# Reordered attention and output-projection work on the tensor engine: score matmuls split around the transposes, conv halves of the projection started earlier, PSUM banks reassigned

A Trainium2 kernel in raw Bass, reviewed for correctness before it was run.

## The reference

~~~python
import jax, jax.numpy as jnp
from jax import lax
import numpy as np
D_MODEL = 1024
BATCH = 1
SEQ = 512
DEPTH = 1
DEC_BATCH = 1
DEC_SEQ = 2048
PAST_LEN = 128
HEAD_DIM = 64
N_HEADS = 8
N_KV_HEADS = 2
ATTN_W = N_HEADS * HEAD_DIM
KV_W = N_KV_HEADS * HEAD_DIM
CONV_W = D_MODEL - ATTN_W
CONV_GROUPS = 8
CONV_K = 31
WINDOW = 128
BLOCK = 128
D_FF = 2816
FFN_CONV_K = 3
IN_W = ATTN_W + 2 * KV_W + 2 * CONV_W
NEG_INF = -1e30
kernel_name = "hymba_swa_conformer_convffn_encoder"
def _rms(x, g, eps=1e-6):
    xf = x.astype(jnp.float32)
    y = xf * lax.rsqrt(jnp.mean(xf * xf, axis=-1, keepdims=True) + eps)
    return (y * g.astype(jnp.float32)).astype(x.dtype)
def _layernorm(x, g, b, eps=1e-5):
    xf = x.astype(jnp.float32)
    mu = jnp.mean(xf, axis=-1, keepdims=True)
    var = jnp.mean(jnp.square(xf - mu), axis=-1, keepdims=True)
    y = (xf - mu) * lax.rsqrt(var + eps)
    return (y * g.astype(jnp.float32) + b.astype(jnp.float32)).astype(x.dtype)
def _dwconv(x, w, b):
    K, C = w.shape
    y = lax.conv_general_dilated(
        x, w[:, None, :].astype(x.dtype), window_strides=(1,),
        padding=[(K // 2, K // 2)], dimension_numbers=("NWC", "WIO", "NWC"),
        feature_group_count=C)
    return y + b.astype(x.dtype)
def _alibi_slopes(n):
    return jnp.asarray(np.array([2.0 ** (-8.0 * (h + 1) / n) for h in range(n)], dtype=np.float32))
def _window_attention(q, k, v, sink):
    B, T, H, hd = q.shape
    KVH = k.shape[2]
    G = H // KVH
    nb = T // BLOCK
    qb = q.reshape(B, nb, BLOCK, KVH, G, hd).astype(jnp.float32)
    def band(t):
        tb = t.reshape(B, nb, BLOCK, KVH, hd)
        tp = jnp.pad(tb, ((0, 0), (1, 1), (0, 0), (0, 0), (0, 0)))
        return jnp.concatenate([tp[:, :-2], tp[:, 1:-1], tp[:, 2:]], axis=2)
    kb = band(k).astype(jnp.float32)
    vb = band(v)
    s = jnp.einsum("bnqkgd,bnskd->bnkgqs", qb, kb) * (hd ** -0.5)
    blk = jnp.arange(nb)[:, None]
    qpos = blk * BLOCK + jnp.arange(BLOCK)[None, :]
    kpos = (blk - 1) * BLOCK + jnp.arange(3 * BLOCK)[None, :]
    dist = jnp.abs(qpos[:, :, None] - kpos[:, None, :])
    valid = (dist <= WINDOW) & (kpos[:, None, :] >= 0) & (kpos[:, None, :] < T)
    slopes = _alibi_slopes(H).reshape(KVH, G)
    bias = -slopes[None, :, :, None, None] * dist[:, None, None].astype(jnp.float32)
    s = jnp.where(valid[:, None, None], s + bias[None], NEG_INF)
    sink_col = jnp.broadcast_to(sink.astype(jnp.float32).reshape(1, 1, KVH, G, 1, 1), s.shape[:-1] + (1,))
    p = jax.nn.softmax(jnp.concatenate([s, sink_col], axis=-1), axis=-1)[..., :-1]
    o = jnp.einsum("bnkgqs,bnskd->bnqkgd", p.astype(v.dtype), vb)
    return o.reshape(B, T, H * hd)
def _layer(x, norm1_g, w_in, q_norm_g, k_norm_g, attn_sink, conv_dw_w, conv_dw_b,
           conv_ln_g, conv_ln_b, w_out, norm2_g, ffn_w_gate, ffn_w_up, ffn_dw_w,
           ffn_dw_b, ffn_w_down):
    B, T, _ = x.shape
    h = _rms(x, norm1_g)
    proj = h @ w_in
    q, k, v, c = jnp.split(proj, [ATTN_W, ATTN_W + KV_W, ATTN_W + 2 * KV_W], axis=-1)
    q = _rms(q.reshape(B, T, N_HEADS, HEAD_DIM), q_norm_g)
    k = _rms(k.reshape(B, T, N_KV_HEADS, HEAD_DIM), k_norm_g)
    v = v.reshape(B, T, N_KV_HEADS, HEAD_DIM)
    attn = _window_attention(q, k, v, attn_sink)
    a, gate = jnp.split(c, 2, axis=-1)
    u = a * jax.nn.sigmoid(gate)
    u = _dwconv(u, conv_dw_w, conv_dw_b)
    u = jax.nn.silu(_layernorm(u, conv_ln_g, conv_ln_b))
    x = x + jnp.concatenate([attn, u], axis=-1) @ w_out
    h2 = _rms(x, norm2_g)
    g = jax.nn.silu(_dwconv(h2 @ ffn_w_gate, ffn_dw_w, ffn_dw_b))
    x = x + (g * (h2 @ ffn_w_up)) @ ffn_w_down
    return x
def _trunk(x, norm1_g, w_in, q_norm_g, k_norm_g, attn_sink, conv_dw_w, conv_dw_b,
           conv_ln_g, conv_ln_b, w_out, norm2_g, ffn_w_gate, ffn_w_up, ffn_dw_w,
           ffn_dw_b, ffn_w_down):
    for l in range(DEPTH):
        x = _layer(x, norm1_g[l], w_in[l], q_norm_g[l], k_norm_g[l], attn_sink[l],
                   conv_dw_w[l], conv_dw_b[l], conv_ln_g[l], conv_ln_b[l], w_out[l],
                   norm2_g[l], ffn_w_gate[l], ffn_w_up[l], ffn_dw_w[l], ffn_dw_b[l],
                   ffn_w_down[l])
    return x
def setup_inputs(seed: int = 0) -> dict:
    key = jax.random.key(seed)
    ks = jax.random.split(key, 20)
    f32 = jnp.float32
    nrm = lambda k, shape, s: jax.random.normal(k, shape, dtype=f32) * s
    L = DEPTH
    return {
        "x_prompt": nrm(ks[0], (BATCH, SEQ, D_MODEL), 1.0),
        "x_sample": nrm(ks[1], (DEC_BATCH, DEC_SEQ, D_MODEL), 1.0),
        "norm1_g": 1.0 + nrm(ks[2], (L, D_MODEL), 0.02),
        "w_in": nrm(ks[3], (L, D_MODEL, IN_W), D_MODEL ** -0.5),
        "q_norm_g": 1.0 + nrm(ks[4], (L, HEAD_DIM), 0.02),
        "k_norm_g": 1.0 + nrm(ks[5], (L, HEAD_DIM), 0.02),
        "attn_sink": nrm(ks[6], (L, N_HEADS), 0.5),
        "conv_dw_w": nrm(ks[7], (L, CONV_K, CONV_W), CONV_K ** -0.5),
        "conv_dw_b": nrm(ks[8], (L, CONV_W), 0.02),
        "conv_ln_g": 1.0 + nrm(ks[9], (L, CONV_W), 0.02),
        "conv_ln_b": nrm(ks[10], (L, CONV_W), 0.02),
        "w_out": nrm(ks[11], (L, D_MODEL, D_MODEL), D_MODEL ** -0.5),
        "norm2_g": 1.0 + nrm(ks[12], (L, D_MODEL), 0.02),
        "ffn_w_gate": nrm(ks[13], (L, D_MODEL, D_FF), D_MODEL ** -0.5),
        "ffn_w_up": nrm(ks[14], (L, D_MODEL, D_FF), D_MODEL ** -0.5),
        "ffn_dw_w": nrm(ks[15], (L, FFN_CONV_K, D_FF), FFN_CONV_K ** -0.5),
        "ffn_dw_b": nrm(ks[16], (L, D_FF), 0.02),
        "ffn_w_down": nrm(ks[17], (L, D_FF, D_MODEL), D_FF ** -0.5),
    }
def reference(x_prompt, x_sample, norm1_g, w_in, q_norm_g, k_norm_g, attn_sink, conv_dw_w,
              conv_dw_b, conv_ln_g, conv_ln_b, w_out, norm2_g, ffn_w_gate, ffn_w_up,
              ffn_dw_w, ffn_dw_b, ffn_w_down):
    y_prompt = _trunk(x_prompt, norm1_g, w_in, q_norm_g, k_norm_g, attn_sink, conv_dw_w,
                      conv_dw_b, conv_ln_g, conv_ln_b, w_out, norm2_g, ffn_w_gate, ffn_w_up,
                      ffn_dw_w, ffn_dw_b, ffn_w_down)
    y_sample = _trunk(x_sample, norm1_g, w_in, q_norm_g, k_norm_g, attn_sink, conv_dw_w,
                      conv_dw_b, conv_ln_g, conv_ln_b, w_out, norm2_g, ffn_w_gate, ffn_w_up,
                      ffn_dw_w, ffn_dw_b, ffn_w_down)
    return (y_prompt, y_sample)
_drawn_inputs = setup_inputs
def setup_inputs(seed=0):
    import zlib
    import numpy as np
    out = dict(_drawn_inputs(seed))
    spreads = {}
    factors = {'norm1_g': 5.109,
     'q_norm_g': 8.0,
     'k_norm_g': 8.0,
     'attn_sink': 4.739,
     'conv_dw_b': 11.722,
     'conv_ln_g': 19.151,
     'conv_ln_b': 17.843,
     'norm2_g': 4.075,
     'ffn_dw_b': 5.963}
    for name, (base, spread) in spreads.items():
        noise = np.random.default_rng([zlib.crc32(name.encode()), seed]).standard_normal(out[name].shape)
        drawn = base * np.exp(spread * noise) if base else spread * noise
        out[name] = __import__('jax').numpy.asarray(drawn.astype(out[name].dtype))
    for name, factor in factors.items():
        out[name] = (out[name] * factor).astype(out[name].dtype)
    return out
~~~

## The kernel before

This version passed the check below.

Parts that the change does not touch are left out, as marked.

~~~python
from contextlib import ExitStack
import numpy as np
import concourse.bass as bass
from concourse import mybir
F32 = mybir.dt.float32
F32R = mybir.dt.float32r
ALU = mybir.AluOpType
ACT = mybir.ActivationFunctionType
P = 128
D_MODEL = 1024
PROMPT, SAMPLE = 512, 2048
TOKENS = PROMPT + SAMPLE
HEADS, KV_HEADS, HEAD_DIM = 8, 2, 64
GROUP = HEADS // KV_HEADS
ATTN_W = HEADS * HEAD_DIM
KV_W = KV_HEADS * HEAD_DIM
CONV_W = D_MODEL - ATTN_W
TAPS = 31
HALO = TAPS // 2
WINDOW = 128
D_FF = 2816
FFN_TAPS = 3
KT = D_MODEL // P
CT = CONV_W // P
FT = D_FF // P
AT = ATTN_W // P
TA = 256
STEPS = TOKENS // TA
PROJ = 2 * CT + 2 + AT
NORMED = 1 + AT
F_V, F_G = NORMED, NORMED + 1
SLOTS = 5
NORM_ROWS = NORMED * KV_HEADS
C_PICK = 2 * P
C_SPREAD = C_PICK + 2 * NORM_ROWS - KV_HEADS
C_BIAS = C_SPREAD + NORMED * P
TB = 512
CHUNKS = TOKENS // TB
BLOCKS = TB // P
UNITS = BLOCKS * KV_HEADS
BAND = 3 * P
CONV_UNITS = CHUNKS * CT
PAIR_OPS = 2 * TAPS
CONV_OPS = CONV_UNITS * TAPS
SQUARE_AFTER = (4, 5, 7, 8, 10)
GLU_AFTER = (0,)
CONV_A = (0, 0, 39, 39, 40, 50, 48, 47, 47, 43)
CONV_B_UNITS = ((5, 5, 5, 5, 5, 5, 5, 5), (8, 7, 5, 5, 5, 5, 6, 7), (8, 7, 6, 6, 6, 6, 7, 8),
                (8, 8, 7, 7, 6, 6, 6, 6), (0,) * 8)
CONV_B_OUT = (3, 3, 5, 1, 6, 0, 4, 3)
CONV_B_CHUNKS = 3
OUT_BANKS = (6, 4, 5, 7, 4, 5, 7, 6)
PROMPT_U = PROMPT + 2 * HALO
U_COLS = PROMPT_U + SAMPLE + 2 * HALO
TC = 428
WINDOWS = 6
OUT_COLS = TC * WINDOWS
PAD_COLS = OUT_COLS + 2
PAD_SPANS = ((0, 1), (1 + PROMPT, 1), (2 + TOKENS, PAD_COLS - TOKENS - 2))
ZERO_STORES = 4 + 2 * len(PAD_SPANS)
TH = TC + 2
W_PIECE = 8
DOWN_PIECES = -(-FT // W_PIECE)
TILES_F = 2 * FT
TILES_D = KT * DOWN_PIECES
TILES_W = TILES_F + TILES_D
RING = 4
NEG = -1e30
PARAM_SPLIT = [("g1", KT), ("g2", KT), ("conv_w", CT * TAPS), ("conv_b", CT), ("ln_g", CT), ("ln_b", CT),
               ("ffn_w", FT * FFN_TAPS), ("ffn_b", FT), ("q_g", 1), ("k_g", 1), ("sink", HEADS)]
PARAM_AT = {}
PARAM_COLS = 0
for _name, _n in PARAM_SPLIT:
    PARAM_AT[_name] = PARAM_COLS
    PARAM_COLS += _n
def padded(c):
    return 1 + TB * c + (1 if TB * c >= PROMPT else 0)
def u_window(c):
    return 0 if c == 0 else PROMPT_U + TB * (c - 1)
def u_column(t):
    return HALO + TA * t if TA * t < PROMPT else PROMPT_U + HALO + TA * t - PROMPT
def unit_last_op(unit):
    return PAIR_OPS * (unit // 2) + PAIR_OPS - 2 + unit % 2
def encoder_layer(nc, x, x_tok, w_in, w_out, w_ffn, w_down, params, consts, y):
    with ExitStack() as ctx:
        def dram(name, shape):
            return nc.dram_tensor(name, shape, F32, kind="Internal").ap()
# ... lines 88 to 94 left out
        def sb(name, shape, dt=F32):
            return ctx.enter_context(nc.sbuf_tensor(name, shape, dt))
        def pair(name, shape, dt=F32):
            return [sb(f"{name}{i}", shape, dt) for i in range(2)]
        def sem(name):
            return ctx.enter_context(nc.semaphore(name))
        bank = [ctx.enter_context(nc.psum_tensor(f"bank{i}", [P, 512], F32)) for i in range(8)]
        par = sb("par", [P, PARAM_COLS])
        ones = sb("ones", [P, P])
        pick = sb("pick", [P, 2 * NORM_ROWS - KV_HEADS])
        ident = sb("ident", [P, P])
        eps = sb("eps", [P, 2])
# ... lines 107 to 109 left out
        t_rs = pair("t_rs", [P, TA // P])
        mx, m4, nm4, es4, rs4, ee4, dn4, ri4 = (pair(name, [P, GROUP]) for name in (
            "row_max", "shift", "neg_shift", "sink_shifted", "row_sum", "sink_exp", "denom", "inv_denom"))
        base0 = -(-nc.sbuf_base // 32) * 32
        tile_b = 4 * P * KT
        R_QK = KT * tile_b
        R_LO = PROJ * tile_b
        R_LO2 = R_LO + KT * tile_b
        R_H1 = 2 * PROJ * tile_b
        R_SM = R_H1 + 2 * 4 * KT * TA
        R_QN = R_SM + 8 * 4 * TA + 4 * NORMED * P
        R_CV = R_QN + NORMED * 4 * TA
        conv_b = -(-4 * (TB + 2 * HALO) // 32) * 32 + 4 * TB
        R_PR = R_CV + 4 * conv_b
# ... lines 124 to 151 left out
        wo_lo, = run(R_LO, ("wo_lo", [P, KT, KT, P], F32R))
        s0, s1, pt0, pt1 = run(R_QK, ("S0", [P, GROUP, BAND], F32), ("S1", [P, GROUP, BAND], F32),
                               ("PT0", [P, 3, TB], F32), ("PT1", [P, 3, TB], F32))
        S, PT = [s0, s1], [pt0, pt1]
# ... lines 156 to 277 left out
        block = ctx.enter_context(nc.Block())
        def kts(c, n):
            first = n == 0 and c in (0, 1)
            last = n == BLOCKS - 1 and c in (0, CHUNKS - 1)
            return [k for k in range(3) if not (k == 0 and first) and not (k == 2 and last)]
        def band_blocks(c):
            return (1 if c in (0, 1) else 0), BLOCKS + 2 - (1 if c in (0, CHUNKS - 1) else 0)
        def unit_of(U):
            c, u = divmod(U, UNITS)
            n, g = divmod(u, KV_HEADS)
# ... lines 288 to 295 left out
        def _(sp):
# ... lines 297 to 304 left out
            def store_qk(t, m):
                M = NORMED * t + m
# ... lines 307 to 312 left out
            def load_qk(c):
                if c > 0:
                    sp.wait_ge(s_qk, GROUP * UNITS * c)
                else:
                    for m in range(NORMED):
# ... lines 318 to 360 left out
            for d in (x2_d, h2_d):
                dv = d.rearrange("k p n -> p k n")
                for a, n in PAD_SPANS:
                    sp.dma_start(dv[:, :, a:a + n], zeros[:, 0:KT * n].rearrange("p (k n) -> p k n", k=KT),
                                 allow_slow_non_contiguous=True).then_inc(s_zst, 16)
            for t in range(STEPS):
                if 1 <= t and t + 1 < STEPS:
# ... lines 368 to 398 left out
            for c in range(CHUNKS):
# ... lines 400 to 403 left out
                else:
# ... lines 405 to 412 left out
                    for n in range(2):
                        sp.dma_start(wraw[n][:], w_ffn[n]).then_inc(s_rw[n], 16)
                sp.wait_ge(s_x2, KT * (c + 1))
                sp.dma_start(x2_d.rearrange("k p n -> p k n")[:, :, padded(c):padded(c) + TB], xb[:]) \
                  .then_inc(s_x2st, 16)
# ... lines 418 to 475 left out
        def _(act):
# ... lines 477 to 494 left out
            def qk_square(t, m):
                M = NORMED * t + m
# ... lines 497 to 533 left out
            def ln_swish(c):
                act.wait_ge(s_l["scaled"], c + 1)
                for j in range(CT):
                    nc.scalar.activation(cc[:, j, :], cc[:, j, :], ACT.Silu, bias=col("ln_b", j),
                                         scale=col("ln_g", j)).then_inc(s_l["swish"], 1)
            def ln_high(c, j):
                act.wait_ge(s_l["swish"], CT * c + j + 1)
                if c > 0:
# ... lines 542 to 561 left out
            for t in range(STEPS):
                last = t == STEPS - 1
                for m in range(len(SQUARE_AFTER) if t == 0 else 0, NORMED):
                    qk_square(t, m)
                act.wait_ge(s_pj, PROJ * t + F_V + 1)
# ... lines 567 to 577 left out
                for j in range(CT):
# ... lines 579 to 582 left out
                    nc.scalar.activation(sig[j % 2][:], proj_bank(n), ACT.Sigmoid).then_inc(s_sig, 1)
                    if last and j == 1:
                        ln_mean(0)
                    if last and j == 2:
                        ln_squares(0, 0)
                    if last and j == 3:
                        ln_squares(0, 1)
                    if not last and j == 0:
                        h_high(t + 1)
                if t + 2 < STEPS:
                    token_squares(t + 2)
            def exps(U):
                act.wait_ge(s_nm, U + 1)
                if U >= 2:
                    act.wait_ge(s_dn, U - 1)
                ks = unit_of(U)[3]
                for t in range(GROUP):
                    s_ = S[U % 2][:, t, P * ks[0]:P * (ks[-1] + 1)]
                    nc.scalar.activation(s_, s_, ACT.Exp, bias=nm4[U % 2][:, t:t + 1],
                                         accum_out=rs4[U % 2][:, t:t + 1]).then_inc(s_ex, 1)
                act.wait_ge(s_es, U + 1)
                nc.scalar.activation(ee4[U % 2][:], es4[U % 2][:], ACT.Exp).then_inc(s_ee, 1)
            def normalise(U):
                act.wait_ge(s_ri, U + 1)
                ks = unit_of(U)[3]
                for t in range(GROUP):
                    p_ = S[U % 2][:, t, P * ks[0]:P * (ks[-1] + 1)]
                    nc.scalar.activation(p_, p_, ACT.Copy, scale=ri4[U % 2][:, t:t + 1]).then_inc(s_p, 1)
            def copy_t(U, kt):
# ... lines 612 to 615 left out
            def attn_high(U):
                c, n, g, _ = unit_of(U)
                act.wait_ge(s_pv, U + 1)
                if c > 0 and n == 0:
                    act.wait_ge(s_wo, KT * c)
                rows = slice(HEAD_DIM * g, HEAD_DIM * (g + 1))
# ... lines 622 to 631 left out
            def weight_high(n, slot, turn):
                act.wait_ge(s_rw[slot], 16 * (turn + 1))
                act.wait_ge(s_used, n + 1)
                nc.scalar.activation(whi[slot][:], wraw[slot][:], ACT.Copy).then_inc(s_fhi, 1)
            def window_high(w):
                act.wait_ge(s_hw, 16 * (w + 1))
                if w > 0:
                    act.wait_ge(s_used, RING + TILES_W * (w - 1) + TILES_F)
                nc.scalar.activation(hw_hi[:], hw_raw[:], ACT.Copy).then_inc(s_hwhi, 1)
            exps(0)
            normalise(0)
            ln_scale(0)
            exps(1)
            for c in range(CHUNKS):
                for u in range(UNITS):
                    U = UNITS * c + u
                    for kt in kts(c, u // KV_HEADS):
                        copy_t(U, kt)
                        if kt == 1 and u > 0:
                            attn_high(U - 1)
                    if u + 1 < UNITS:
                        normalise(U + 1)
                    if c == 0:
                        wo_high(u)
                    if c == 0 and u == 2:
                        ln_swish(0)
                    if c > 0 and u == 1:
                        norm2_log(c - 1)
                    if c > 0 and u == 2:
                        norm2_scale(c - 1)
                    if 3 <= u < 3 + CT:
                        ln_high(c, u - 3)
                    if u + 2 < UNITS:
                        exps(U + 2)
                attn_high(UNITS * c + UNITS - 1)
                more = c + 1 < CHUNKS
                for o in range(KT):
                    n = KT * c + o
                    act.wait_ge(s_x2, n + 1)
                    if o >= 2:
                        act.wait_ge(s_n2a, (KT - 1) * c + max(o - 2, 1))
                    elif c == 0:
                        act.wait_ge(s_wolo, KT)
                    else:
                        act.wait_ge(s_n2a, (KT - 1) * c)
                    nc.scalar.activation(sq[o % 2][:], xb[:, o, :], ACT.Square).then_inc(s_x2q, 1)
                    if more:
                        if o == 1:
                            ln_mean(c + 1)
                            ln_squares(c + 1, 0)
                        if o == 2:
                            ln_squares(c + 1, 1)
                        if o == 3:
                            exps(UNITS * (c + 1))
                        if o == 4:
                            normalise(UNITS * (c + 1))
                        if o == 5:
                            ln_scale(c + 1)
                            exps(UNITS * (c + 1) + 1)
                            ln_swish(c + 1)
                    else:
                        if o == 1:
                            act.sem_inc(s_gb, 2)
# ... lines 695 to 697 left out
            def gate_up(w, i, s):
                base, turns = TILES_W * w, TILES_W // RING * w
                J = FT * w + 2 * i + s
# ... lines 701 to 714 left out
            for w in range(WINDOWS):
                base = TILES_W * w
                turns = TILES_W // RING * w
                with act.Fori(1 if w == 0 else 0, FT // 2) as i:
                    for s in range(2):
                        gate_up(w, i, s)
                for o in range(KT):
                    for s in range(DOWN_PIECES):
                        n = TILES_F + DOWN_PIECES * o + s + 2
                        if base + n < TILES_W * WINDOWS:
                            weight_high(base + n, n % RING, turns + n // RING)
                    if o == 2 and w + 1 < WINDOWS:
                        window_high(w + 1)
        @block.vector
        def _(dve):
            def conv_ops(first, count):
                for m in range(first, min(first + count, CONV_OPS)):
# ... lines 732 to 736 left out
                    if tap == 0:
# ... lines 738 to 740 left out
                        nc.vector.tensor_scalar(acc[:], win[:, 0:TB], w_tap, col("conv_b", j), ALU.mult, ALU.add) \
                          .then_inc(s_cv, 1)
                    else:
                        dve.wait_ge(s_cv, m - 1)
                        nc.vector.scalar_tensor_tensor(acc[:], win[:, tap:tap + TB], w_tap, acc[:],
# ... lines 746 to 781 left out
            def qk_norm(t, m):
                M = NORMED * t + m
                dve.wait_ge(s_qc, M + 1)
                dve.wait_ge(s_qsp, M + 1)
                nc.vector.scalar_tensor_tensor(qk[m][:], qk[m][:], col("k_g") if m == 0 else qg[:, 0:1],
                                               spread_bank[m % 2][:, 0:TA], ALU.mult, ALU.mult).then_inc(s_qn, 1)
            def glu(t, j):
# ... lines 789 to 817 left out
            def ln_apply(c):
                dve.wait_ge(s_l["scale"], c + 1)
                nc.vector.tensor_tensor(cc[:], cc[:], ln_st[:].rearrange("p (o n) -> p o n", o=1)
                                        .to_broadcast([P, CT, TB]), ALU.mult).then_inc(s_l["scaled"], 1)
            def ln_low(c, j):
                dve.wait_ge(s_l["hi"], CT * c + j + 1)
                nc.vector.tensor_tensor(cat_lo[:, AT + j, :], cc[:, j, :], cat_hi[:, AT + j, :].bitcast(F32),
# ... lines 825 to 834 left out
            for t in range(STEPS):
# ... lines 836 to 845 left out
                if not last:
                    norm_h(t + 1)
                else:
                    ln_add(0)
                conv_slot(t, 9, slots)
# ... lines 851 to 854 left out
                if not last:
                    h_low(t + 1)
                else:
                    ln_centre(0)
                conv_slot(t, 11, slots)
# ... lines 860 to 867 left out
            def add_bias(U):
                c, n, g, ks = unit_of(U)
                cols = slice(P * ks[0], P * (ks[-1] + 1))
                if U >= 2:
                    dve.wait_ge(s_t, t_end(U - 2))
                if U == 0:
                    dve.wait_ge(s_bias, 16)
                    dve.wait_ge(s_pj, PROJ * STEPS)
                for t in range(GROUP):
                    dve.wait_ge(s_qk, GROUP * U + t + 1)
                    nc.vector.tensor_tensor_reduce(out=S[U % 2][:, t, cols], in0=bank[t][:, cols],
                                                   in1=bias[:, GROUP * g + t, cols], scale=1.0, scalar=NEG,
                                                   op0=ALU.add, op1=ALU.max, accum_out=mx[U % 2][:, t:t + 1]) \
                      .then_inc(s_sb, 1)
                sink = par[:, PARAM_AT["sink"] + GROUP * g:PARAM_AT["sink"] + GROUP * (g + 1)]
                dve.wait_ge(s_sb, GROUP * (U + 1))
                nc.vector.tensor_tensor(m4[U % 2][:], mx[U % 2][:], sink, ALU.max).then_inc(s_m4, 1)
                dve.wait_ge(s_m4, U + 1)
                nc.vector.tensor_scalar(nm4[U % 2][:], m4[U % 2][:], -1.0, None, ALU.mult).then_inc(s_nm, 1)
                nc.vector.tensor_tensor(es4[U % 2][:], sink, m4[U % 2][:], ALU.subtract).then_inc(s_es, 1)
            def invert_sums(U):
                dve.wait_ge(s_ex, GROUP * (U + 1))
                dve.wait_ge(s_ee, U + 1)
                nc.vector.tensor_tensor(dn4[U % 2][:], rs4[U % 2][:], ee4[U % 2][:], ALU.add).then_inc(s_dn, 1)
                dve.wait_ge(s_dn, U + 1)
                nc.vector.reciprocal(ri4[U % 2][:], dn4[U % 2][:]).then_inc(s_ri, 1)
            def attn_low(U):
                c, n, g, _ = unit_of(U)
                rows = slice(HEAD_DIM * g, HEAD_DIM * (g + 1))
                dve.wait_ge(s_ahi, U + 1)
# ... lines 898 to 906 left out
            def norm2_add(c, o):
                n = (KT - 1) * c + o
                dve.wait_ge(s_x2q, KT * c + o + 1)
                if o == 1:
                    if c > 0:
                        dve.wait_ge(s_n2m, c)
                    nc.vector.tensor_tensor(n2_acc[:], sq[0][:], sq[1][:], ALU.add).then_inc(s_n2a, 1)
                else:
                    dve.wait_ge(s_n2a, n - 1)
                    nc.vector.tensor_tensor(n2_acc[:], n2_acc[:], sq[o % 2][:], ALU.add).then_inc(s_n2a, 1)
            def norm2_apply(c, ks):
                dve.wait_ge(s_n2s, c + 1)
                for k in ks:
                    n = KT * c + k
                    if n >= 2:
                        dve.wait_ge(s_h2st[k % 2], 16 * (n // 2))
                    nc.vector.scalar_tensor_tensor(tmp[k % 2][:], xb[:, k, :], col("g2", k), n2_rs[:],
                                                   ALU.mult, ALU.mult).then_inc(s_h2, 1)
            def weight_low(n, slot):
                dve.wait_ge(s_fhi, n + 1)
                nc.vector.tensor_tensor(wlo[slot][:], wraw[slot][:], whi[slot][:].bitcast(F32), ALU.subtract) \
                  .then_inc(s_flo, 1)
            def window_low(w):
                dve.wait_ge(s_hwhi, w + 1)
                nc.vector.tensor_tensor(hw_lo[:], hw_raw[:], hw_hi[:].bitcast(F32), ALU.subtract).then_inc(s_hwlo, 1)
            add_bias(0)
            add_bias(1)
            for i in range(2):
                dve.wait_ge(s_ust[i], 16 * CT * STEPS // 2)
            dve.wait_ge(s_vst, 16 * STEPS)
            invert_sums(0)
            ln_apply(0)
            conv_at = sum(CONV_A)
            for c in range(CHUNKS):
                more = c + 1 < CHUNKS
                for u in range(UNITS):
                    U = UNITS * c + u
                    if u + 1 < UNITS:
                        invert_sums(U + 1)
                    if u > 0:
                        attn_low(U - 1)
                    if u + 2 < UNITS:
                        add_bias(U + 2)
                    if 4 <= u < 4 + CT:
                        ln_low(c, u - 4)
                    conv_ops(conv_at, CONV_B_UNITS[c][u])
                    conv_at += CONV_B_UNITS[c][u]
                    if c == 0:
                        wo_low(u)
                    elif 2 <= u < 6:
                        norm2_apply(c - 1, (2 * u - 4, 2 * u - 3))
                attn_low(UNITS * c + UNITS - 1)
                for o in range(KT):
                    n = KT * c + o
                    dve.wait_ge(s_wo, n + 1)
                    if o == 0:
                        dve.wait_ge(s_xb, 16 * (c + 1))
                    nc.vector.tensor_tensor(xb[:, o, :], bank[OUT_BANKS[o]][:], xb[:, o, :], ALU.add) \
                      .then_inc(s_x2, 1)
                    if o >= 2:
                        norm2_add(c, o - 1)
                    if more:
                        if o == 0:
                            ln_add(c + 1)
                        if o == 2:
                            ln_add_squares(c + 1, 0)
                        if o == 3:
                            ln_add_squares(c + 1, 1)
                            add_bias(UNITS * (c + 1))
                        if o == 4:
                            invert_sums(UNITS * (c + 1))
                        if o == 5:
                            add_bias(UNITS * (c + 1) + 1)
                            ln_apply(c + 1)
                    else:
                        if o == 1:
                            dve.sem_inc(s_flo, RING)
# ... lines 984 to 986 left out
                    if c < CONV_B_CHUNKS:
                        conv_ops(conv_at, CONV_B_OUT[o])
                        conv_at += CONV_B_OUT[o]
                    if more and o == 1:
                        ln_centre(c + 1)
                norm2_add(c, KT - 1)
            def gate_up(w, i, s):
                base = TILES_W * w
                J = FT * w + 2 * i + s
# ... lines 996 to 1026 left out
            for w in range(WINDOWS):
                base = TILES_W * w
                with dve.Fori(1 if w == 0 else 0, FT // 2) as i:
                    for s in range(2):
                        gate_up(w, i, s)
                for o in range(KT):
                    n = KT * w + o
                    for s in range(DOWN_PIECES):
                        tile = TILES_F + DOWN_PIECES * o + s + 2
                        if base + tile < TILES_W * WINDOWS:
                            weight_low(base + tile, tile % RING)
                    if o == 2 and w + 1 < WINDOWS:
                        window_low(w + 1)
                    dve.wait_ge(s_used, RING + base + TILES_F + DOWN_PIECES * (o + 1))
# ... lines 1041 to 1046 left out
        def _(pe):
            def spread_scale(t):
# ... lines 1049 to 1052 left out
                for b in range(TA // P):
                    mm = nc.tensor.matmul(bank[6][:, P * b:P * (b + 1)], t_rs[t % 2][:, b:b + 1].to_broadcast([P, P]),
                                          ident[:], start=True, stop=True)
                mm.then_inc(s_nst, 1)
            def bank_free(n):
# ... lines 1058 to 1062 left out
                elif (f - F_G) % 2 == 0:
                    pe.wait_ge(s_u, CT * t + (f - F_G) // 2 + 1)
                else:
                    pe.wait_ge(s_sig, CT * t + (f - F_G) // 2 + 1)
            def project(t, f):
# ... lines 1068 to 1087 left out
            def qk_sum(t, m):
                pe.wait_ge(s_qs, NORMED * t + m + 1)
                if m == 0 and t > 0:
                    pe.wait_ge(s_qn, NORMED * t)
                at0 = NORM_ROWS - KV_HEADS * (m + 1)
                nc.tensor.matmul(bank[5][0:NORM_ROWS, 0:TA], pick[:, at0:at0 + NORM_ROWS], q_sq[(NORMED * t + m) % 2][:],
                                 start=(m == 0), stop=(m == NORMED - 1)).then_inc(s_qss, 1)
            def qk_spread(t, m):
                M = NORMED * t + m
# ... lines 1097 to 1099 left out
                nc.tensor.matmul(spread_bank[m % 2][:, 0:TA],
                                 spread[0:NORM_ROWS, P * m:P * (m + 1)], q_inv[0:NORM_ROWS, :],
                                 start=True, stop=True).then_inc(s_qsp, 1)
            def ln_sum(c):
                pe.wait_ge(s_l["added"], (CT - 1) * (c + 1))
                if c == 0:
                    pe.wait_ge(s_hf, KT * STEPS)
                    pe.wait_ge(s_v, STEPS)
                else:
                    pe.wait_ge(s_x2, KT * (c - 1) + 1)
                nc.tensor.matmul(bank[6][:], ones[:], ln_acc[:], start=True, stop=True).then_inc(s_l["sum"], 1)
            def ln_var(c):
                pe.wait_ge(s_l["sq_added"], (CT - 1) * (c + 1))
                pe.wait_ge(s_l["mean"], c + 1)
                nc.tensor.matmul(bank[6][:], ones[:], ln_acc[:], start=True, stop=True).then_inc(s_l["var"], 1)
            pe.wait_ge(s_par, 32)
            spread_scale(0)
            pe.wait_ge(s_ones, 48)
            for t in range(STEPS):
                last = t == STEPS - 1
                for f in range(PROJ):
                    project(t, f)
                    if 1 <= f <= F_V:
                        qk_sum(t, f - 1)
                    if f == F_G:
                        transpose_v(t)
                    if f == F_G + 1:
                        qk_spread(t, 0)
                        qk_spread(t, 1)
                        if not last:
                            spread_scale(t + 1)
                    if f == F_G + 2:
                        qk_spread(t, 2)
                        qk_spread(t, 3)
                    if f == F_G + 3:
                        qk_spread(t, 4)
                    if last and f == F_G + 3:
                        ln_sum(0)
            def scores(U):
                c, n, g, ks = unit_of(U)
                rows = slice(HEAD_DIM * g, HEAD_DIM * (g + 1))
                if U % UNITS == 0:
                    pe.wait_ge(s_qkl, 32 * (c + 1))
                if U == 0:
                    for m in range(PROJ * STEPS - SLOTS, PROJ * STEPS):
                        bank_free(m)
                for t in range(GROUP):
                    if U > 0:
                        pe.wait_ge(s_sb, GROUP * (U - 1) + t + 1)
                    nc.tensor.matmul(bank[t][:, P * ks[0]:P * (ks[-1] + 1)], qw[rows, t, P * n:P * (n + 1)],
                                     kw[rows, P * (n + ks[0]):P * (n + ks[-1] + 1)], start=True, stop=True) \
                      .then_inc(s_qk, 1)
            def transposes(U):
                c, n, g, ks = unit_of(U)
                if U == 0:
                    pe.wait_ge(s_qrt, STEPS)
                elif U % UNITS == 0:
                    pe.wait_ge(s_x2, KT * c - 2)
                for kt in ks:
                    i = t_seq[U, kt]
                    if i >= 2:
                        pe.wait_ge(s_pt, i - 1)
                    for t in range(GROUP):
                        pe.wait_ge(s_p, GROUP * U + t + 1)
                        mm = nc.tensor.transpose(bank[4 + i % 2][:, P * t:P * (t + 1)],
                                                 S[U % 2][:, t, P * kt:P * (kt + 1)], ident[:])
                    mm.then_inc(s_t, 1)
            def values(U):
                c, n, g, ks = unit_of(U)
                if U > 0:
                    pe.wait_ge(s_alo, U)
                if U % UNITS == 0:
                    pe.wait_ge(s_vl, 16 * (c + 1))
                    if c > 0:
                        pe.wait_ge(s_x2, KT * c - 1)
                for kt in ks:
                    pe.wait_ge(s_pt, t_seq[U, kt] + 1)
                    mm = nc.tensor.matmul(bank[7][:], vw[:, n + kt, :], PT[U % 2][:, kt, :],
                                          start=(kt == ks[0]), stop=(kt == ks[-1]))
                mm.then_inc(s_pv, 1)
            def norm2_sum(c):
                pe.wait_ge(s_n2a, (KT - 1) * (c + 1))
                if c + 1 < CHUNKS:
                    pe.wait_ge(s_l["log"], c + 2)
                nc.tensor.matmul(bank[6][:], ones[:], n2_acc[:], start=True, stop=True).then_inc(s_n2m, 1)
            def out_half(c, o, attn):
                ks = range(AT) if attn else range(AT, KT)
                if attn:
                    pe.wait_ge(s_alo, UNITS * (c + 1))
                else:
                    pe.wait_ge(s_l["lo"], CT * (c + 1))
                    if c == 0:
                        pe.wait_ge(s_wolo, o + 1)
                    if o == 0 and c > 0:
                        pe.wait_ge(s_n2l, c)
                    if o in (1, 2):
                        pe.wait_ge(s_pt, t_end(UNITS * (c + 1) - 1))
                    if o == 3:
                        pe.wait_ge(s_alo, UNITS * (c + 1))
                    if o >= 4:
                        before = max(i for i in range(o) if OUT_BANKS[i] == OUT_BANKS[o])
                        pe.wait_ge(s_x2, KT * c + before + 1)
                    if o == KT - 1 and c + 1 < CHUNKS:
                        pe.wait_ge(s_l["log"], c + 2)
                for k in ks:
                    for i, (l, r) in enumerate(((wo_hi, cat_hi), (wo_hi, cat_lo), (wo_lo, cat_hi))):
                        mm = nc.tensor.matmul(bank[OUT_BANKS[o]][:], l[:, o, k, :], r[:, k, :],
                                              start=(k == AT and i == 0), stop=(k == AT - 1 and i == 2))
                if attn:
                    mm.then_inc(s_wo, 1)
            scores(0)
            ln_var(0)
            scores(1)
            for c in range(CHUNKS):
                for u in range(UNITS):
                    U = UNITS * c + u
                    transposes(U)
                    if u == 1 and c > 0:
                        norm2_sum(c - 1)
                    if u + 2 < UNITS:
                        scores(U + 2)
                    if u == UNITS - 1:
                        out_half(c, 0, False)
                    values(U)
                if c == CHUNKS - 1:
                    pe.sem_inc(s_used, RING)
                out_half(c, 1, False)
                out_half(c, 0, True)
                out_half(c, 1, True)
                for o in range(1, KT):
                    if o > 1:
                        out_half(c, o, False)
                        if o == 4 and c + 1 < CHUNKS:
                            ln_var(c + 1)
                        out_half(c, o, True)
                    if c + 1 < CHUNKS:
                        if o == 1:
                            ln_sum(c + 1)
                        if o == 2:
                            scores(UNITS * (c + 1))
                        if o == 4:
                            scores(UNITS * (c + 1) + 1)
            passes = ((whi, hw_hi), (whi, hw_lo), (wlo, hw_hi))
            def gate(w, i, s):
                J, base = FT * w + 2 * i + s, TILES_W * w
                pe.wait_ge(s_flo, base + 4 * i + 2 * s + 1 + RING)
                pe.wait_ge(s_gb, J + 1)
                x_ = 0
                for k in range(KT):
                    for l, r in passes:
                        mm = nc.tensor.matmul(bank[s][:, 0:TH], l[2 * s][:, k, :], r[:, k, :],
                                              start=(x_ == 0), stop=(x_ == 3 * KT - 1))
                        x_ += 1
                mm.then_inc(s_used, 1)
            def up(w, i, s):
                J, base = FT * w + 2 * i + s, TILES_W * w
                pe.wait_ge(s_flo, base + 4 * i + 2 * s + 2 + RING)
                pe.wait_ge(s_m, J + 1)
                x_ = 0
                for k in range(KT):
                    for l, r in passes:
                        mm = nc.tensor.matmul(bank[2 + s][:, 0:TC], l[2 * s + 1][:, k, :], r[:, k, 1:TC + 1],
                                              start=(x_ == 0), stop=(x_ == 3 * KT - 1))
                        x_ += 1
                mm.then_inc(s_used, 1)
            for w in range(WINDOWS):
                base = TILES_W * w
                pe.wait_ge(s_hwlo, w + 1)
                if w == 0:
                    for s in range(2):
# ... lines 1270 to 1272 left out
                        up(0, 0, s)
                with pe.Fori(1 if w == 0 else 0, FT // 2) as i:
                    for s in range(2):
                        gate(w, i, s)
                        up(w, i, s)
                pe.wait_ge(s_mlo, FT * (w + 1))
                for o in range(KT):
# ... lines 1280 to 1283 left out
                    for s in range(DOWN_PIECES):
# ... lines 1285 to 1287 left out
                        for k in range(W_PIECE * s, min(W_PIECE * (s + 1), FT)):
                            if o == 0 and k >= FT - 2:
                                pe.wait_ge(s_mlo, FT * w + k + 3)
                            for l, r in ((whi, mid_hi(k)), (whi, mid_lo(k)), (wlo, mid_hi(k))):
# ... lines 1292 to 1295 left out
def constants():
    ones = np.ones((P, P), np.float32)
    pick = np.zeros((P, 2 * NORM_ROWS - KV_HEADS), np.float32)
    pick[:, NORM_ROWS - KV_HEADS:NORM_ROWS] = np.kron(np.eye(KV_HEADS), np.ones((HEAD_DIM, 1)))
    spread = np.zeros((P, NORMED * P), np.float32)
    spread[:NORM_ROWS] = np.kron(np.eye(NORM_ROWS), np.ones((1, HEAD_DIM)))
# ... lines 1302 to 1311 left out
def kernel(**inputs):
# ... lines 1313 to 1317 left out
    q, k, v, glu_a, glu_g = np.split(w_in, [ATTN_W, ATTN_W + KV_W, ATTN_W + 2 * KV_W, ATTN_W + 2 * KV_W + CONV_W], 1)
    q = q.reshape(D_MODEL, KV_HEADS, GROUP, HEAD_DIM).transpose(0, 2, 1, 3).reshape(D_MODEL, ATTN_W)
    glu = np.stack([weight_tiles(glu_a), weight_tiles(glu_g)], 1).reshape(2 * CT, P, KT, P)
    w_in_t = np.concatenate([weight_tiles(k), weight_tiles(q), weight_tiles(v), glu], 0)
    w_out = i["w_out"][0]
    attn_rows = w_out[:ATTN_W].reshape(KV_HEADS, GROUP, HEAD_DIM, D_MODEL).transpose(1, 0, 2, 3)
    w_out_t = weight_tiles(np.concatenate([attn_rows.reshape(ATTN_W, D_MODEL), w_out[ATTN_W:]], 0))
    w_ffn = np.stack([weight_tiles(i["ffn_w_gate"][0]), weight_tiles(i["ffn_w_up"][0])], 1)
# ... lines 1326 to 1329 left out
    packed = {
# ... lines 1331 to 1336 left out
        "q_g": np.tile(i["q_norm_g"][0], 2)[:, None], "k_g": np.tile(i["k_norm_g"][0], 2)[:, None],
        "sink": np.tile(i["attn_sink"][0], (P, 1)),
# ... lines 1339 to 1344 left out
    arrays = {name: np.ascontiguousarray(a) for name, a in arrays.items()}
    nc = bacc.Bacc("TRN2", target_bir_lowering=False, num_devices=1)
    args = [nc.dram_tensor(name, a.shape, mybir.dt.from_np(a.dtype), kind="ExternalInput").ap()
            for name, a in arrays.items()]
    y = nc.dram_tensor("y_t", (KT, P, OUT_COLS), F32, kind="ExternalOutput").ap()
# ... lines 1350 to 1356 left out
~~~

## The change

The change fills waiting time on the tensor engine in the attention phase. The score matmuls of units 2 to 7 of each chunk are split into two pairs of heads, and the first pair goes between the transposes. The conv halves of output tiles 0 and 1 move into the last two units of a chunk, where no scores remain to be issued. To allow this, tile 1 takes score bank 0, the other tiles shift banks, and the layernorm hi/lo split runs one unit earlier.

~~~diff
--- before.py
+++ after.py
@@ -48,9 +48,9 @@
 CONV_B_UNITS = ((5, 5, 5, 5, 5, 5, 5, 5), (8, 7, 5, 5, 5, 5, 6, 7), (8, 7, 6, 6, 6, 6, 7, 8),
                 (8, 8, 7, 7, 6, 6, 6, 6), (0,) * 8)
 CONV_B_OUT = (3, 3, 5, 1, 6, 0, 4, 3)
 CONV_B_CHUNKS = 3
-OUT_BANKS = (6, 4, 5, 7, 4, 5, 7, 6)
+OUT_BANKS = (6, 0, 4, 5, 7, 4, 5, 6)
 PROMPT_U = PROMPT + 2 * HALO
 U_COLS = PROMPT_U + SAMPLE + 2 * HALO
 TC = 428
 WINDOWS = 6
@@ -658,10 +658,10 @@
                     if c > 0 and u == 1:
                         norm2_log(c - 1)
                     if c > 0 and u == 2:
                         norm2_scale(c - 1)
-                    if 3 <= u < 3 + CT:
-                        ln_high(c, u - 3)
+                    if 2 <= u < 2 + CT:
+                        ln_high(c, u - 2)
                     if u + 2 < UNITS:
                         exps(U + 2)
                 attn_high(UNITS * c + UNITS - 1)
                 more = c + 1 < CHUNKS
@@ -946,10 +946,10 @@
                     if u > 0:
                         attn_low(U - 1)
                     if u + 2 < UNITS:
                         add_bias(U + 2)
-                    if 4 <= u < 4 + CT:
-                        ln_low(c, u - 4)
+                    if 3 <= u < 3 + CT:
+                        ln_low(c, u - 3)
                     conv_ops(conv_at, CONV_B_UNITS[c][u])
                     conv_at += CONV_B_UNITS[c][u]
                     if c == 0:
                         wo_low(u)
@@ -1134,28 +1134,30 @@
                     if f == F_G + 3:
                         qk_spread(t, 4)
                     if last and f == F_G + 3:
                         ln_sum(0)
-            def scores(U):
+            def scores(U, heads=range(GROUP)):
                 c, n, g, ks = unit_of(U)
                 rows = slice(HEAD_DIM * g, HEAD_DIM * (g + 1))
                 if U % UNITS == 0:
                     pe.wait_ge(s_qkl, 32 * (c + 1))
+                    if c > 0:
+                        pe.wait_ge(s_x2, KT * (c - 1) + 2)
                 if U == 0:
                     for m in range(PROJ * STEPS - SLOTS, PROJ * STEPS):
                         bank_free(m)
-                for t in range(GROUP):
+                for t in heads:
                     if U > 0:
                         pe.wait_ge(s_sb, GROUP * (U - 1) + t + 1)
                     nc.tensor.matmul(bank[t][:, P * ks[0]:P * (ks[-1] + 1)], qw[rows, t, P * n:P * (n + 1)],
                                      kw[rows, P * (n + ks[0]):P * (n + ks[-1] + 1)], start=True, stop=True) \
                       .then_inc(s_qk, 1)
-            def transposes(U):
-                c, n, g, ks = unit_of(U)
+            def transposes(U, ks):
+                c = U // UNITS
                 if U == 0:
                     pe.wait_ge(s_qrt, STEPS)
                 elif U % UNITS == 0:
-                    pe.wait_ge(s_x2, KT * c - 2)
+                    pe.wait_ge(s_x2, KT * c - 1)
                 for kt in ks:
                     i = t_seq[U, kt]
                     if i >= 2:
                         pe.wait_ge(s_pt, i - 1)
@@ -1169,10 +1171,8 @@
                 if U > 0:
                     pe.wait_ge(s_alo, U)
                 if U % UNITS == 0:
                     pe.wait_ge(s_vl, 16 * (c + 1))
-                    if c > 0:
-                        pe.wait_ge(s_x2, KT * c - 1)
                 for kt in ks:
                     pe.wait_ge(s_pt, t_seq[U, kt] + 1)
                     mm = nc.tensor.matmul(bank[7][:], vw[:, n + kt, :], PT[U % 2][:, kt, :],
                                           start=(kt == ks[0]), stop=(kt == ks[-1]))
@@ -1191,13 +1191,15 @@
                     if c == 0:
                         pe.wait_ge(s_wolo, o + 1)
                     if o == 0 and c > 0:
                         pe.wait_ge(s_n2l, c)
-                    if o in (1, 2):
+                    if o == 1:
+                        pe.wait_ge(s_sb, GROUP * UNITS * (c + 1))
+                    if o in (2, 3):
                         pe.wait_ge(s_pt, t_end(UNITS * (c + 1) - 1))
-                    if o == 3:
+                    if o == 4:
                         pe.wait_ge(s_alo, UNITS * (c + 1))
-                    if o >= 4:
+                    if o > 4:
                         before = max(i for i in range(o) if OUT_BANKS[i] == OUT_BANKS[o])
                         pe.wait_ge(s_x2, KT * c + before + 1)
                     if o == KT - 1 and c + 1 < CHUNKS:
                         pe.wait_ge(s_l["log"], c + 2)
@@ -1212,27 +1214,29 @@
             scores(1)
             for c in range(CHUNKS):
                 for u in range(UNITS):
                     U = UNITS * c + u
-                    transposes(U)
+                    ks = kts(c, u // KV_HEADS)
+                    transposes(U, ks[:-1])
+                    if u + 2 < UNITS:
+                        scores(U + 2, (0, 1))
+                    transposes(U, ks[-1:])
                     if u == 1 and c > 0:
                         norm2_sum(c - 1)
                     if u + 2 < UNITS:
-                        scores(U + 2)
-                    if u == UNITS - 1:
-                        out_half(c, 0, False)
+                        scores(U + 2, (2, 3))
+                    else:
+                        out_half(c, u + 2 - UNITS, False)
                     values(U)
                 if c == CHUNKS - 1:
                     pe.sem_inc(s_used, RING)
-                out_half(c, 1, False)
-                out_half(c, 0, True)
-                out_half(c, 1, True)
-                for o in range(1, KT):
-                    if o > 1:
+                out_half(c, 2, False)
+                for o in range(KT):
+                    if o > 2:
                         out_half(c, o, False)
-                        if o == 4 and c + 1 < CHUNKS:
-                            ln_var(c + 1)
-                        out_half(c, o, True)
+                    if o == 4 and c + 1 < CHUNKS:
+                        ln_var(c + 1)
+                    out_half(c, o, True)
                     if c + 1 < CHUNKS:
                         if o == 1:
                             ln_sum(c + 1)
                         if o == 2:
~~~

## The check

The check is the build for the chip, then a run in the instruction-level simulator with its race detector on. The run must end, and the outputs must be finite and agree with the reference within bounds. The ways it can end:

A. it passes
B. a data race: two accesses to the same memory (SBUF, PSUM or DRAM) that nothing orders, a PSUM bank conflict among them
C. a semaphore race: a wait that different increments can meet, or an increment or clear that is not ordered with a wait and can change what the wait sees
D. deadlock or hang: instructions wait on each other for ever, whether the build finds the cycle, the simulator stops, or the run times out
E. NaN or inf turns up in an output or on the way
F. wrong values: finite, but they differ from the reference by more than the check allows
G. a read of memory that was never written or still holds another tile's data, or an access out of bounds
H. the build refuses the kernel: no space, an operand or instruction that the hardware rules do not allow, or a check of the builder such as low-precision accumulation
I. the chip stops the program with an error

## The review, before the run

**Bank map.** `OUT_BANKS = (6, 0, 4, 5, 7, 4, 5, 6)`. Each reuse needs a wait.

- Bank 0, tile 1. The last reader before it is `add_bias` of the chunk's unit 7. The wait `s_sb >= GROUP * UNITS * (c + 1)` = 32(c+1) is exactly the count after that unit. No scores are issued at u=6 or u=7.
- Bank 0, next chunk. `scores` waits for `s_x2 >= KT * (c - 1) + 2`, which is the residual add of tile 1.
- Bank 0, after the last chunk, when `gate(0, 0, 0)` writes it. Tile 5 has already made PE wait for `s_x2 >= KT*c + 3`, so the add of tile 1 is done whatever `s_gb` says.
- Banks 4 and 5, tiles 2 and 3. They wait for `s_pt` at `t_end` of the last unit. Tiles 5 and 6 get `before` = 2 and 3, so `s_x2` 8c+3 and 8c+4. The next chunk's transposes wait for `KT * c - 1`, the add of tile 6.
- Bank 7, tile 4. It waits for `s_alo >= 8(c+1)`, the last reader of the values. The wait removed from `values` is covered: `transposes` of the same unit comes first on PE and waits for 8c-1, while tile 4 needs only 8c-3.
- Bank 6, tiles 0 and 7. The order through `s_n2l`, `ln_sum`'s `s_x2` wait and `s_l["log"]` is kept. `norm2_sum` stays at u=1, well before tile 0 opens at u=6.

**Open accumulation groups.** Tiles 0, 1 and 2 are now open together, in banks 6, 0 and 4. The Trainium skill's PSUM page says a first matmul clears written-bits over its own bank only. Nothing else writes these three banks until the attention halves close them. The k order per tile is unchanged, so the sums are too.

**Deadlock at u=6, the place that deserves the least trust.** `out_half(c, 0, False)` now stands before `values(6)` and waits for all four `ln_low`.
- DVE issues `ln_low(c, 3)` at u=6, after `invert_sums(7)` and `attn_low(5)`.
- `invert_sums(7)` needs `exps(7)`, issued by ACT at u=5, and that needs `scores(7)`, issued by PE at u=5.
- `attn_low(5)` needs `values(5)` and the kt=1 copy of unit 6. Both transpose calls of unit 6 precede `out_half`.
- `ln_high(c, 3)` is on ACT at u=5.
- `values(6)` already needed `attn_low(5)`, so the earlier conv operations on DVE add no new dependency.

**Split scores.** `scores(U+2, (0, 1))` waits for `s_sb` of unit U+1, made by DVE one iteration earlier. That step needs only `t_end(U-1)`. `add_bias(U+2)` needs the last transpose of U, which does not wait for that `add_bias`. `s_qk` still rises in head order 0 to 3. Splitting `ks` keeps the `t_seq` order; `ks` has two or three members, so neither part is empty.

**Chunk boundary.** `scores(next)` at o=2 now needs the add of tile 1. That needs `out_half(c, 1, True)`, already issued, and `ln_add(c+1)`, which `ln_sum(c+1)` required already. `s_wo` still counts tiles in order.

**Layernorm timing.** ACT now starts `ln_high` at u=2. For c=0, `ln_swish(0)` is issued at u=2 just ahead of it. DVE keeps one unit behind. For c>0 the hidden wait in `ln_high` presumably protects `cat_hi`. ACT has already seen `s_x2` reach 8c in the previous tile loop, so the earlier chunk's matmuls are complete anyway.

**Weights in chunk 0.** `s_wolo >= o + 1` is met: tile 0 needs 1 at u=6, tile 1 needs 2 at u=7, tile 2 needs 3.

**What stays open.** The SBUF overlay is not shown. If the conv rows of `cat_hi` shared bytes with something released only during unit 2 of chunk 0, the earlier write would race. The phase A matmuls are finished by then, since `add_bias(0)` waits for `s_pj`, so this is unlikely.

No operand shape or dtype changes, and no new name is left unbound.

Chances: A 88%, B 4%, C 1%, D 3%, E 0.5%, F 1.5%, G 1%, H 0.5%, I 0.5%.

Forecast: A.

## The result

The version passed the check.

## Which parts matter

Each of these was run through the same check:

- the change without its part at lines 1143 to 1146 (from `if U == 0:`) of the kernel before: failed with a data race ("PsumBankConflict: PSUM bank conflict (core 0): DVE READ(bank0) and the earlier PE WRITE(bank0) both use PSUM bank 0, partitions 0-31, and nothing orders them: the earlier instruction is PE instruction #3523 and engine DVE is only synchronized with PE instructions through #3522. Two engines may not access one 2048-byte PSUM bank within the same 32-partition quadrant at the same time, reads included and whether or not their bytes overlap (here partitions 0-127 on PE and 0-127 on DVE): the bank is one single-ported RAM per partition and the hardware does no")
- the change without its part at lines 1173 to 1199 (from `if c > 0:`) of the kernel before: was refused by the build ("ValueError: max() iterable argument is empty /   line 1354, in kernel: encoder_layer(nc, *args, y) /   line 1046, in encoder_layer: @block.tensor")

## Why

The pass comes down to bank ownership and engine order. The two runs with a part left out support this only in part.

**Bank 0 at the chunk boundary.** Output tile 1 now sits in bank 0. DVE reads it in the `xb[:, o, :]` add at o=1, and PE writes bank 0 again in `scores(UNITS * (c + 1))` at o=2. The new line `pe.wait_ge(s_x2, KT * (c - 1) + 2)` orders the two, because there `c` is the next chunk and the count covers tiles 0 and 1. `ln_sum` does not do this job: DVE issues `ln_add(c + 1)` at o=0, before the add of tile 1. Without the new wait, or with +1 in place of +2, that read and write would be unordered. That case alone was not run.

**The head filter.** The first run restored `for t in range(GROUP):` and also dropped that wait, while the two calls per unit stayed. Every call then issues all four heads, so each split unit writes bank 0 twice.

The reported conflict fits this repeat. `add_bias(U + 2)` waits for `s_t` at `t_end(U)`, the last transpose of unit U. The next PE instruction in most trips is head 0 of the second call, which writes bank 0. DVE's `s_qk` wait was already met by the first call at the latest. The tool's #3522 and #3523 are adjacent, as this reading predicts.

With only the `s_x2` wait missing, `ln_sum` and all of `out_half(c, 2, True)` lie between the matmul that DVE waits for and the rewriting score. The run therefore says little about that wait.

**Waits tied to the bank map.** The second run kept the old conditions in `out_half` and the old `s_x2` wait in `values`. With `o >= 4`, tile 4 looks for an earlier tile in bank 7. Tiles 0 to 3 use 6, 0, 4 and 5, so `max()` gets nothing and the build stops. This shows that `if o > 4:` must move with `OUT_BANKS`. It tests none of the race protection.

By reading, the moved counts fit:
- Tiles 5 and 6 are the last in banks 4 and 5, so `transposes` waits for `KT * c - 1`. The old `KT * c - 2` would leave tile 6's read unordered (not run).
- The wait removed from `values` is covered by that one, since the transposes come first on PE and tile 4 is the last in bank 7.
- The `s_sb` wait for tile 1 is already implied: PE has seen `s_p` for unit 7, which follows `add_bias(7)` through ACT and DVE.

**The conv half at u=6.** PE issues `out_half(c, 0, False)` before `values(6)`, and it waits for all four `ln_low`. DVE now issues the fourth at u=6, after `attn_low(5)`. At the old place it would be at u=7, after `attn_low(6)`, which needs `values(6)`. PE would wait at the conv half, DVE at `attn_low(6)`, and neither would move. The shift `if 3 <= u < 3 + CT:` prevents this (not run without it).

**Scores between transposes.** `scores(U + 2, (0, 1))` waits for `add_bias(U + 1)`, which needs `t_end(U - 1)` and not the transposes of U still to come. Asking for one unit more would need `add_bias(U + 2)`, which waits for those transposes, and would hang (not run).

**Open sums.** Tiles 0, 1 and 2 hold open groups in banks 6, 0 and 4. Each starts once, at `k == AT and i == 0`, and nothing else writes those banks before the attention halves.

**Not settled.** The runs isolate neither the `s_x2` wait nor the layernorm shift. The SBUF overlay is left out, so its safety rests on the pass alone.

## On a chip

The pass says nothing about whether the new order is faster, and no run on a chip is shown. The Trainium skill's PSUM page says that a collision on the chip raises an error while the program runs on and data can be wrong, so the bank ordering matters there as much as in the simulator.

## The review in hindsight

The forecast was right. Two steps decided it: the bank-by-bank walk, which found the new `s_x2` wait for tile 1, and the trace of u=6, which placed `ln_low(c, 3)` after `attn_low(5)` and ahead of anything that needs `values(6)`.

Two points were thinner than they could be. On the split scores the review traced the waits and said that `s_qk` keeps its order. It did not say that the call sites depend on `for t in heads`, and the first run shows that restoring the old loop there, along with dropping the wait, brings a PSUM conflict. On u=6 it showed the new order free of a cycle without noting that the old place of `ln_low` would have closed one. Neither affects the verdict.

## What to carry to other kernels

When output tiles move to other PSUM banks, list the last reader of every bank and recompute each wait count and each tile-number condition from the new map. A stale condition may stop the build, as it did here, but a stale count need not. When a call is split in two, check that the callee honours the split: issuing all the work twice rewrites a bank whose reader was released by the first call's increments.
